# A change to a kernel

A Trainium2 kernel in Tile. Each change is traced through the code before it is run; then its result is given, and at the end why.

## The inputs

From the reference program:

~~~python
D_MODEL = 1024
BATCH = 1
SEQ = 512
DEPTH = 1
D_MIX = D_MODEL
ATTN_WIDTH = D_MIX // 2
HEAD_DIM = 64
N_HEADS = ATTN_WIDTH // HEAD_DIM
CONV_WIDTH = D_MIX - ATTN_WIDTH
CONV_GROUPS = CONV_WIDTH // HEAD_DIM
CONV_K = 31
D_IN = 3 * ATTN_WIDTH + N_HEADS + 2 * CONV_WIDTH
D_FF = int(math.ceil((8 * D_MODEL / 3) / 256) * 256)
Q_BLOCK = 128
N_MOD = 6
EPS = 1e-6
DEPTH_2 = 2
N_A_LAYERS = DEPTH_2 // 2
N_B_LAYERS = DEPTH_2 - N_A_LAYERS
M_EXPAND = 2
M_D_INNER = M_EXPAND * D_MODEL
M_HEADDIM = 64
M_HEADS = M_D_INNER // M_HEADDIM
M_GROUPS = 4
M_D_STATE = 128
M_D_CONV = 4
M_CHUNK = 128
M_CONV_DIM = M_D_INNER + 2 * M_GROUPS * M_D_STATE
M_IN_DIM = 2 * M_D_INNER + 2 * M_GROUPS * M_D_STATE + M_HEADS
SB_HEAD_DIM = 64
SB_HEADS = D_MODEL // SB_HEAD_DIM
SB_WIDTH = SB_HEADS * SB_HEAD_DIM
SB_BLOCK = 128
_drawn_inputs = setup_inputs
def setup_inputs(seed=0):
    out = dict(first_inputs(seed))
    for name, value in second_inputs(seed + 1).items():
        if name != "x":
            out[name + "_2"] = value
    return out
def setup_inputs(seed=0):
    import zlib
    import numpy as np
    out = dict(_drawn_inputs(seed))
    spreads = {}
    factors = {'conv_b': 8.0,
     'conv_ln_g': 3.706,
     'conv_ln_b': 8.0,
     'mix_pre_g': 2.847,
     'mix_post_g': 3.576,
     'ffn_pre_g': 2.721,
     'ffn_post_g': 4.053,
     'ada_b': 3.491,
     'ada_b_2': 4.789,
     'norm_g_2': 2.669,
     'm_conv_b_2': 8.0,
     'm_d_2': 11.914,
     'm_norm_g_2': 4.145,
     'kv_ada_b_2': 8.0,
     'kv_norm_g_2': 8.0}
    for name, (base, spread) in spreads.items():
        noise = np.random.default_rng([zlib.crc32(name.encode()), seed]).standard_normal(out[name].shape)
        drawn = base * np.exp(spread * noise) if base else spread * noise
        out[name] = __import__('jax').numpy.asarray(drawn.astype(out[name].dtype))
    for name, factor in factors.items():
        out[name] = (out[name] * factor).astype(out[name].dtype)
    return out
~~~

## The kernel

This version passes the check below. Parts that the changes do not touch are left out, as marked.

~~~python
from contextlib import ExitStack, nullcontext
from itertools import zip_longest
import concourse.bass as bass
import concourse.tile as tile
from concourse import mybir
from concourse._compat import with_exitstack
F32 = mybir.dt.float32
F32R = mybir.dt.float32r
I32 = mybir.dt.int32
BF16 = mybir.dt.bfloat16
AF = mybir.ActivationFunctionType
ALU = mybir.AluOpType
AX = mybir.AxisListType
P = 128
S = 512
D = 1024
NT = S // P
KD = D // P
EPS = 1e-6
NEG = -1.0e30
# ... lines 21 to 27 stand in the diff
    "attend": 15, "attend_last": 190, "ba": 100, "bb": -800, "bc": 200, "bd": 100, "be": 25, "bf": -770, "bl":
    -400, "bn": 90, "bp": -200, "br": -5, "bt": -50, "chain": 100, "colsum": 50, "conv.evac": 20, "conv.fin": 200,
    "conv.split": 0, "conv.sum": -100, "conv.tap": -800, "decay": -860, "erows": 190, "evac": -390, "evac_t": 430,
    "factor": 400, "ffn.ba": 40, "ffn.bb": -400, "ffn.bc": 200, "ffn.bd": -25, "ffn.be": 0, "ffn.bf": -25,
    "ffn.bl": 210, "ffn.bn": 100, "ffn.bp": -20, "ffn.br": 0, "ffn.colsum": 0, "ffn.evac": 400, "ffn.evac_t": -25,
    "ffn.fin": 0, "ffn.load": 25, "ffn.osplit": -770, "ffn.split": -820, "ffn.sum": -370, "fin": 400, "fox.ba":
    220, "fox.bb": 0, "fox.bc": 410, "fox.bd": -400, "fox.be": 25, "fox.bf": 70, "fox.bl": -400, "fox.bn": 400,
    "fox.bp": 0, "fox.br": 10, "fox.colsum": 50, "fox.evac": 25, "fox.evac_t": -110, "fox.fin": 90, "fox.load":
    -200, "fox.osplit": 400, "fox.split": 0, "fox.tap": 25, "gate": -180, "keys": -860, "ln": 35, "load": 170,
# ... lines 37 to 43 stand in the diff
RATE = (1, 2, 2, 4)
TAPS = (4, 9, 11, 4, 5, 4, 1, 2, 8, 3, 8, 13, 0, 5, 7, 7, 8, 18, 11, 0, 6, 0, 0, 0, 0, 0)
WARM = (5, 1, 1, 1, 4, 0, 6, 5)
AHEAD = 11
BOUNDARY = ("m0 a0 b0 m1 m2 a1 c0 n0 e0 c1 a2 r0 n1 f0 e1 r1 m3 c2 a3 n2 p0 e2 f1 c3 n3 e3 r2 l0 f2 p1 l1 r3 p2 "
            "l2 f3 p3 l3")
class Unit:
    def __init__(self, w, k0, nk, c0, nc, big=False, whole=False):
        self.src = w[k0 * P : (k0 + nk) * P, c0 : c0 + nc].rearrange("(k p) c -> p k c", p=P)
        self.nk, self.nc, self.big, self.whole = nk, nc, big, whole
        self.parts = None
class Sums:
    def __init__(self, w, k, c0, f):
        self.src = w[k * P : (k + 1) * P, c0 : c0 + D].rearrange("(k p) c -> p k c", p=P)
        self.nk, self.nc, self.f, self.k = 1, D, f, k
class Out:
    def __init__(self, b, w, ktiles, acts, big=()):
        self.b, self.acts, self.ktiles = b, acts, ktiles
        self.units = [b.add(Unit(w, k, 1, 0, D, big=i in big)) for i, k in enumerate(ktiles)]
        self.n = len(ktiles)
        self.nsplit, self.sp, self.pss, self.next = 0, {}, {}, [0] * NT
    def split(self, i):
        nc = self.b.nc
        if i // 2 not in self.sp:
            self.sp[i // 2] = self.b.big(F32R)
        sp, j, a = self.sp[i // 2], i % 2, self.acts(self.ktiles[i])
        nc.scalar.copy(sp[:, j, :], a)
        nc.vector.tensor_tensor(sp[:, 2 + j, :], a, sp[:, j, :].bitcast(F32), ALU.subtract)
        self.nsplit += 1
    def steps(self, ts, ks, ahead=0):
        def step(t, hf, i):
            b = self.b
            if t not in self.pss:
                self.pss[t] = [b.psum("pa" if t < 2 else "ps") for _ in range(2)]
            while self.nsplit <= i:
                with b.prio("osplit"):
                    self.split(self.nsplit)
            wh, wl = b.take(self.units[i])
            if self.nsplit <= min(ks[-1] + ahead, self.n - 1):
                with b.prio("osplit"):
                    self.split(self.nsplit)
            sp, j = self.sp[i // 2], i % 2
            tb, cs = slice(t * P, (t + 1) * P), slice(hf * 512, hf * 512 + 512)
            b.mm3(self.pss[t][hf], sp[:, j, tb], sp[:, 2 + j, tb], wh[:, 0, cs], wl[:, 0, cs], i == 0, i == self.n - 1)
            if t == NT - 1 and hf == 1:
                b.drop(self.units[i])
        for t in ts:
            self.next[t] = ks[-1] + 1
        return [lambda t=t, hf=hf, i=i: step(t, hf, i) for t in ts for hf in (0, 1) for i in ks]
    def last(self, t):
        return self.steps([t], range(self.next[t], self.n))
    def rest(self, i0):
        steps = []
        for i in range(i0, self.n - 4, 2):
            steps += self.steps(range(NT), (i, i + 1), 2)
        return steps + self.steps((0, 1), (self.n - 4, self.n - 3), 2)
class Body:
    def __init__(self, ctx, tc, A, out):
        self.tc, self.nc, self.A, self.out = tc, tc.nc, A, out
        pool = lambda name, bufs, **kw: ctx.enter_context(tc.tile_pool(name=name, bufs=bufs, **kw))
        self.cp = pool("cp", 1)
        self.rawp = pool("rawp", NRAW)
        self.whip = pool("whip", NRING)
        self.wlop = pool("wlop", NRING)
        self.bp = pool("bp", 2)
        self.wk = pool("wk", 12)
        self.lp = pool("lp", 13)
        self.sm = pool("sm", 24)
        self.junkp = pool("junkp", 1)
        self.ps = pool("ps", 4, space=bass.MemoryType.PSUM)
        self.dram = pool("dram", 1, space=bass.MemoryType.DRAM)
        self.uid = self.clock = 0
        self.lo_n = 0
        self.stage = ""
        self.plan, self.sums, self.rate = [], [], 1
        self.nload = self.nsplit = self.nraw = self.ring = 0
        self.mods = {}
        self.delayed, self.late = [], []
        self.summing = False
    def instructions(self):
# ... lines 124 to 140 left out
    def run(self, *lists):
        order = [((i + 0.5) / len(l), n, f) for n, l in enumerate(lists) for i, f in enumerate(l)]
        for _, _, f in sorted(order, key=lambda o: o[:2]):
            f()
            self.pump()
    def prio(self, name):
        n = PRIO.get(self.stage + "." + name, PRIO.get(name, 0))
        return self.tc.high_priority(n) if n else nullcontext()
    def at(self, name, steps):
        def f(step):
            with self.prio(name):
                step()
        return [lambda step=step: f(step) for step in steps]
    def urgent(self, f):
        with self.prio("chain"):
# ... lines 156 to 164 left out
    def psum(self, tag="ps"):
        return self.ps.tile([P, 512], F32, tag=tag, name=self.nm(tag))
    def w512(self, dt=F32):
        return self.wk.tile([P, 512], dt, tag="w512", name=self.nm("w"))
# ... lines 169 to 173 left out
    def add(self, u):
        self.plan.append(u)
# ... lines 176 to 180 left out
    def load(self, upto=None):
        while self.nload < (len(self.plan) if upto is None else upto) and self.nraw < NRAW:
# ... lines 183 to 185 left out
            with self.prio("load"):
# ... lines 187 to 190 left out
    def split(self, u):
# ... lines 192 to 194 left out
        if u.whole:
            w = self.whip.tile([P, 1024], F32, tag="whi", name=self.nm("whi"))
            self.ring += 1
            nc.scalar.copy(w[:, :n], u.raw)
# ... lines 199 to 207 left out
        nc.scalar.copy(hi[:, :n], u.raw)
# ... lines 209 to 213 left out
    def advance(self):
# ... lines 215 to 224 left out
        if isinstance(u, Sums):
            with self.prio("sum"):
                u.f(u.raw)
        else:
            with self.prio("split"):
                self.split(u)
        return True
    def pump(self):
        for d in list(self.delayed):
            d[0] -= 1
            if d[0] == 0:
                self.delayed.remove(d)
                with self.prio("fin"):
# ... lines 238 to 244 left out
    def after(self, n, f):
        self.delayed.append([n, f])
# ... lines 247 to 253 left out
    def drop(self, *us):
        self.ring -= sum(not u.big for u in us)
    def mm3(self, ps, lh, ll, rh, rl, first, last):
        mm = self.nc.tensor.matmul
        mm(ps, lhsT=lh, rhs=rh, start=first, stop=False)
        mm(ps, lhsT=lh, rhs=rl, start=False, stop=False)
        mm(ps, lhsT=ll, rhs=rh, start=False, stop=last)
    def proj_f(self, w, c0, ncol, act, evac):
        steps = []
        for u0 in range(0, ncol, 256):
            un = min(256, ncol - u0)
            kk = 4 if un > 128 else KD
            units = [self.add(Unit(w, k0, kk, c0 + u0, un)) for k0 in range(0, KD, kk)]
            for j0 in range(0, un, P):
                box = []
                def step(k, j0=j0, m=min(P, un - j0), kk=kk, un=un, u0=u0, units=units, box=box):
                    if k == 0:
                        box.append(self.psum("pa"))
# ... lines 272 to 277 left out
                    if k == KD - 1:
                        with self.prio("evac"):
                            evac((u0 + j0) // P, box[0])
                steps += [lambda k=k, f=step: f(k) for k in range(KD)]
        return steps
    def proj_32(self, w, c0, act, bias, evac):
        nc = self.nc
        u = self.add(Unit(w, 0, KD, c0, 32, whole=True))
        box = []
        def step(k0):
            if k0 == 0:
                box.append(self.psum("pa"))
# ... lines 290 to 298 left out
        def out():
            x = self.w512()
            nc.scalar.activation(x, box[0], AF.Identity, bias=bias())
            ps = self.psum()
            for c in range(NT):
                nc.tensor.transpose(ps[:, c * P : (c + 1) * P], x[:, c * P : (c + 1) * P], self.ident)
            evac(ps.rearrange("p (c k n) -> p c n k", c=NT, k=4))
        return [lambda: step(0), lambda: step(4)], out
    def proj_t(self, w, c0, act, evac, first=False):
        units = [self.add(Unit(w, k0, 2, c0, 512, big=first and k0 < 4)) for k0 in range(0, KD, 2)]
        pss = {}
        def step(t, k):
            if k == 0:
                pss[t] = self.psum("pa")
# ... lines 313 to 317 left out
            if t == NT - 1 and k % 2 == 1:
                self.drop(units[k // 2])
            if k == KD - 1:
                if first:
                    self.late.append(lambda: evac(t, pss[t]))
                else:
                    with self.prio("evac_t"):
                        evac(t, pss[t])
        if first:
            return [[lambda t=t, k=k: step(t, k) for k in range(KD)] for t in range(NT)]
        return [lambda t=t, k=k + i: step(t, k) for k in range(0, KD, 2) for t in range(NT) for i in (0, 1)]
    def consts(self):
# ... lines 330 to 337 left out
        self.own = t([P, S], BF16, "own")
        nc.vector.memset(self.own[:, : S - P], 0.0)
        nc.vector.tensor_copy(self.own[:, S - P :], self.ident)
# ... lines 341 to 360 left out
    def rows_to_cols(self, rows, name):
        nc = self.nc
        n = sum(r.shape[0] for r in rows)
        st = self.w512()
        o = 0
        for r in rows:
# ... lines 367 to 369 left out
        def f(ps=None):
            ps = self.psum() if ps is None else ps
            nc.tensor.transpose(ps[:, :n], st[:n, 0:P], self.ident[:n, :n])
            nc.vector.tensor_copy(c, ps[:, :n])
# ... lines 374 to 383 left out
    def ada_sums(self, w, c0, c, fin):
        nc = self.nc
        box = {}
        def step(k):
            def f(raw):
                if k == 0:
                    self.summing = True
                    box["a"] = self.bp.tile([P, D], F32, tag="bc", name=self.nm("acc"))
                acc, ck = box["a"], c[:, k : k + 1]
                if k == 0:
                    nc.vector.tensor_scalar(acc, raw, ck, None, ALU.mult)
                else:
                    nc.vector.scalar_tensor_tensor(acc, raw, ck, acc, ALU.mult, ALU.add)
                if k == KD - 1:
                    self.after(16, lambda: fin(acc))
            return f
        return [Sums(w, k, c0, step(k)) for k in range(KD)]
    def ada_cols(self, w, c0, c, bias, gain, name):
        nc = self.nc
        def fin(acc):
            ps = self.psum()
            with self.prio("colsum"):
# ... lines 406 to 416 left out
        return self.ada_sums(w, c0, c, fin)
    def ada_row(self, w, c0, brow, grow, c, name):
        nc = self.nc
        def fin(acc):
# ... lines 421 to 429 left out
            def row():
                ps, s = self.psum()[:, :256], self.w512()[:, :256]
                with self.prio("colsum"):
# ... lines 433 to 435 left out
                nc.scalar.copy(s, ps)
# ... lines 437 to 439 left out
                self.after(24, done)
            def done():
                if grow is not None:
                    nc.gpsimd.tensor_tensor(G, acc, G, ALU.mult)
                self.mods[name] = acc if grow is None else G
                self.summing = False
            self.after(8, bias)
            self.after(16, row)
        return self.ada_sums(w, c0, c, fin)
    def squares(self, src, scale, dst):
        junk = self.junkp.tile([P, 512], BF16, tag="junk", name=self.nm("junk"))
        self.nc.scalar.activation(junk, src, AF.Square, scale=scale, accum_out=dst)
# ... lines 452 to 462 left out
    def rsqrt(self, m, new):
        nc = self.nc
        i, y, u, mh = new(), new(), new(), new()
        steps = [
# ... lines 467 to 470 left out
        steps += 3 * [
# ... lines 472 to 475 left out
        return y, steps
    def as_row(self, c):
        ps = self.psum()
        for t in range(NT):
# ... lines 480 to 484 left out
    def block(self, t, pss, gate, norm, mod=None, h=None, keep=None):
# ... lines 486 to 489 left out
        ys, ss, rs, xn, pt = [], [], {}, [], []
        def a():
            for hf in range(2):
                if norm:
                    ss.append(self.small())
                    self.squares(pss()[hf], 1.0 / 32.0, ss[hf])
                ys.append(self.w512())
                nc.vector.tensor_tensor(ys[hf], pss()[hf], gate()[:, hs[hf]], ALU.mult)
        def b():
            rs[0] = self.small()
            return self.rstd2(*ss, rs[0]) if norm else []
        def c():
            s2 = [self.small(), self.small()]
            for hf in range(2):
                if norm:
# ... lines 505 to 508 left out
            ss[:] = s2
        def d(y=None):
            rs[1] = self.small() if y is None else y
            return self.rstd2(*ss, rs[1])
        def e():
            for i in range(2):
                xn.append(self.w512())
# ... lines 516 to 519 left out
        def r():
            for i in range(2):
                ps = self.psum("pa" if t < 2 else "ps")
                for k in range(4):
                    nc.tensor.transpose(ps[:, k * P : (k + 1) * P], xn[i][:, k * P : (k + 1) * P], self.ident)
                pt.append(ps.rearrange("p (k c) -> p k c", k=4))
        def f():
            G, Sh = (self.mods[n] for n in mod)
            y = [v.rearrange("p (k c) -> p k c", k=4) for v in xn]
            for k in range(4):
                for i in range(2):
                    g, s = G[:, 4 * i + k : 4 * i + k + 1], Sh[:, 4 * i + k : 4 * i + k + 1]
                    if i == 0:
                        nc.vector.tensor_scalar(y[i][:, k, :], pt[i][:, k, :], g, s, ALU.mult, ALU.add)
                    else:
                        nc.scalar.activation(y[i][:, k, :], pt[i][:, k, :], AF.Identity, scale=g, bias=s)
                if k == 3:
                    for i in range(2):
                        hi, lo = h()[0][i][:, :, tb], h()[1][i][:, :, tb]
                        nc.scalar.copy(hi, y[i])
                        nc.gpsimd.tensor_tensor(lo, y[i], hi.bitcast(F32), ALU.subtract)
            if keep is not None:
                for i in range(2):
                    (nc.scalar.copy, nc.vector.tensor_copy)[i](keep()[i][:, :, tb], pt[i])
        return dict(a=a, b=b, c=c, d=d, e=e, r=r, f=f)
    def boundary(self, out, gate, norm, mod, h, first, keep=None):
        nc = self.nc
        st = [self.block(t, lambda t=t: out.pss[t], gate, norm, mod, h, keep) for t in range(NT)]
        nc.scalar.activation(self.small(), self.ones[:, 0:1], AF.Sqrt, scale=0.0)
        for s in BOUNDARY.split():
            kind, t = s[0], int(s[1])
            with self.prio("b" + kind):
                if kind == "m":
                    self.run(out.last(t))
                elif kind == "p":
                    self.run(first[t])
                elif kind == "n":
                    self.side(st[t]["d"]() if t >= 0 else [], st[t + 1]["b"]() if t + 1 < NT else [])
                elif kind == "b":
                    self.side(st[t]["b"]())
                elif kind == "d":
                    self.side(st[t]["d"]())
                elif kind == "l":
                    self.late.pop(0)()
                else:
                    st[t][kind]()
    def log1p_exp(self, x, n):
        nc = self.nc
        w = self.w512()
        e, s, q, p = (w[:, i * 128 : i * 128 + n] for i in range(4))
        nc.scalar.activation(e, x, AF.Abs)
        nc.scalar.activation(e, e, AF.Exp, scale=-1.0)
        nc.vector.tensor_scalar(q, e, 2.0, None, ALU.add)
        nc.vector.reciprocal(s, q)
        nc.vector.tensor_tensor(s, s, e, ALU.mult)
        nc.vector.tensor_tensor(q, s, s, ALU.mult)
        nc.vector.tensor_scalar(p, q, 1.0 / 17.0, None, ALU.mult)
        for d in (15.0, 13.0, 11.0, 9.0, 7.0, 5.0, 3.0):
            nc.vector.scalar_tensor_tensor(p, p, 1.0 / d, q, ALU.add, ALU.mult)
        nc.vector.scalar_tensor_tensor(p, p, 1.0, s, ALU.add, ALU.mult)
        nc.vector.tensor_scalar(p, p, 2.0, None, ALU.mult)
        return p
    def stack(self, hi, lo, src, r, scale=None):
        nc = self.nc
        if scale is None:
            nc.scalar.copy(hi, src[r : r + 64, :])
            nc.vector.tensor_tensor(lo, src[r : r + 64, :], hi.bitcast(F32), ALU.subtract)
        else:
            nc.scalar.mul(hi, src[r : r + 64, :], scale)
            nc.vector.scalar_tensor_tensor(lo, src[r : r + 64, :], scale, hi.bitcast(F32), ALU.mult, ALU.subtract)
    def stack_q(self, qs, src, e):
        h, l = slice(64 * e, 64 * e + 64), slice(64 - 64 * e, 128 - 64 * e)
        self.stack(qs[h, :], qs[l, :], src, 64 * e, 0.125)
    def stack_k(self, ks, kx, src, e):
        nc = self.nc
        h, l = slice(64 * e, 64 * e + 64), slice(64 - 64 * e, 128 - 64 * e)
        self.stack(ks[h, :], ks[l, :], src, 64 * e)
        nc.scalar.copy(kx[l, :], src[64 * e : 64 * e + 64, :])
        nc.vector.tensor_copy(kx[h, :], ks[l, :].bitcast(F32))
    def qk(self, ps, qs, ks, kx, t, mask, extra=None):
        nc = self.nc
        N = (t + 1) * P
        tb = slice(t * P, N)
        nc.tensor.matmul(ps[:, :N], lhsT=qs[:, tb], rhs=ks[:, :N], start=True, stop=False)
        if mask is not None:
            nc.tensor.matmul(ps[:, tb], lhsT=self.identb, rhs=mask, start=False, stop=False)
        if extra is not None:
            nc.tensor.matmul(ps[:, :N], lhsT=extra[0], rhs=extra[1][:, :N], start=False, stop=False)
        nc.tensor.matmul(ps[:, :N], lhsT=qs[:, tb], rhs=kx[:, :N], start=False, stop=True)
    def probs(self):
        a, b, c, d, e = (self.w512() for _ in range(5))
        return [[a[:, 384:512], c[:, 0:256], a[:, 0:384], d], [b[:, 384:512], c[:, 256:512], b[:, 0:384], e]]
# ... lines 612 to 640 stand in the diff
        act = lambda: self.h
        h = self.h = self.new_h()
        got = {}
        keep = lambda n: lambda j, ps: got.__setitem__(n, ps)
        cu = []
        for k in range(KD):
            cu.append(self.add(Unit(w, k, 1, 1544 + P, 7 * P)))
        c3 = self.proj_f(w, 1544, P, act, keep("val"))
        self.sums = (self.ada_cols(A["ada_w"][0], 4 * D, self.c1, "bG2", "gG2", "G2")
                     + self.ada_cols(A["ada_w"][0], 3 * D, self.c1, "bS2", None, "S2")
                     + self.ada_row(A["ada_w"][0], 2 * D, A["ada_b"][:, 2 * D : 3 * D], A["mix_post_g"], self.c1, "g1"))
        v = []
        pv = self.proj_t(w, 1024, act, lambda t, ps: nc.scalar.copy(v[0][:, t, :], ps))
        lf = []
        def ef(ps):
            f = self.w512()[:, :32]
            f4 = f.rearrange("p (c n) -> p c n", c=NT)
            nc.vector.tensor_reduce(f4, ps[:, :, 0:8, :], AX.X, ALU.add)
            L = self.log1p_exp(f, 32)
            nc.vector.scalar_tensor_tensor(f, f, 0.0, L, ALU.min, ALU.subtract)
            lf.append(f)
        pf, f1 = self.proj_32(w, 1536, act, lambda: self.b_f, ef)
        X, Y, Q = [], [], []
        for i in range(4):
            def eq(j, ps):
                X.append(self.big(F32R))
                if not Y:
                    Y.append(self.big(F32R))
                for e in (0, 1):
                    self.stack_q(X[-1][:, e, :], ps, e)
            def ek(j, ps, i=i):
                for e in (0, 1):
                    self.stack_k(X[-1][:, 2 + e, :], Y[0][:, 2 * (i % 2) + e, :], ps, e)
            self.rate = RATE[i]
            Q.append((self.proj_f(w, i * P, P, act, eq), self.proj_f(w, 512 + i * P, P, act, ek)))
        self.rate = 1
        y, at = [], []
        out = Out(self, A["w_o"][0], list(range(8)),
                  lambda k: at[0][:, k, :] if k < 4 else y[0][:, k - 4, :], big=range(4))
        assert not self.sums
        yield
        taps, ptaps = [], []
        def sigmoid(gate):
            sg = self.w512()
            nc.scalar.activation(sg, gate, AF.Sigmoid)
            return sg
        def conv(ct, val, sg):
            u = us[:, ct, :]
            nc.vector.tensor_tensor(u, val, sg, ALU.mult)
            def tap(d):
                wc = self.conv_w[:, (30 - d) * 4 + ct : (30 - d) * 4 + ct + 1]
                acc = yc[:, ct, d:]
                def f():
                    with self.prio("tap"):
                        g()
                def g():
                    if d == 0:
                        nc.scalar.activation(acc, u, AF.Identity, scale=wc, bias=self.v_conv_b[:, ct : ct + 1])
                    elif d <= NTAP[ct - 1]:
                        nc.vector.scalar_tensor_tensor(acc, u[:, : S - d], wc, acc, ALU.mult, ALU.add)
                    else:
                        p = self.w512()[:, : S - d]
                        nc.scalar.mul(p, u[:, : S - d], wc)
                        nc.gpsimd.tensor_tensor(acc, acc, p, ALU.add)
                return f
            tap(0)()
            return [tap(d) for d in range(1, 31)]
        def some(l, n):
            r, l[:n] = l[:n], []
            return r
        self.stage = "start"
        self.startup()
        acc = [self.psum("pa" if j < 3 else "ps") for j in range(7)]
        tp = []
        for k in range(KD):
            wh, wl = self.take(cu[k])
            self.drop(cu[k])
            if k == KD - 1:
                yc, us = self.big(), self.big()
                y.append(yc)
# ... lines 721 to 728 left out
            for i, (j, a, b) in enumerate(prods):
# ... lines 730 to 738 left out
                if k == KD - 1 and i >= 14 and j in (3, 4, 5, 6):
                    sg = sigmoid(acc[j])
                    if j > 3:
                        tp.append(conv(j - 3, acc[j - 4], sg))
# ... lines 743 to 756 left out
        v.append(self.big())
        self.run(pv, some(taps, TAPS[2]), some(ptaps, TAPS[3]))
# ... lines 759 to 761 left out
        def f2():
            ps = self.psum()
            for c in range(NT):
# ... lines 765 to 775 left out
        at.append(self.big())
        pr = {}
        def scores(i):
            pr[i] = Ps, rs, ri = self.probs(), self.small(8), self.small(8)
            def step(t, e):
                N = (t + 1) * P
                hh = 2 * i + e
                ps = self.psum()
# ... lines 784 to 786 left out
                nc.vector.reduce_max(nm, ps[:, :N], AX.X, negate=True)
                nc.scalar.activation(Ps[e][t], ps[:, :N], AF.Exp, bias=nm,
                                     accum_out=rs[:, 2 * t + e : 2 * t + e + 1])
                if t == NT - 1 and e == 1:
                    nc.vector.reciprocal(ri, rs)
            return [lambda t=t, e=e: step(t, e) for t in range(NT) for e in (0, 1)]
        def attend(i, tag="pa"):
            def done(ps):
                row = self.psum()
                for t in range(NT):
                    for e in (0, 1):
                        nc.tensor.matmul(row[64 * e : 64 * e + 64, t * P : (t + 1) * P], rhs=self.ident,
                                         lhsT=pr[i][2][:, 2 * t + e : 2 * t + e + 1].to_broadcast([P, 64]),
                                         start=True, stop=True)
                R = self.w512()
                nc.scalar.copy(R, row)
                nc.vector.tensor_tensor(at[0][:, i, :], ps, R, ALU.mult)
            return self.pv(lambda: pr[i][0], v[0], i * P, done, tag)
        main = [q for i in range(1, 4) for q in Q[i]]
        box = {}
        def mean():
# ... lines 808 to 811 left out
            mu = self.psum()
# ... lines 813 to 822 left out
        def factor():
            ps, m = self.psum(), self.small(4)
            with self.prio("colsum"):
                for t in range(NT):
                    self.colsum(ps[:, t : t + 1], [box["sq", 3][:, t * P : (t + 1) * P]])
            nc.vector.tensor_scalar(m, ps[:, 0:NT], 1.0 / 512.0, EPS, ALU.mult, ALU.add)
            r, steps = self.rsqrt(m, lambda: self.small(4))
            self.side(steps)
            box["r"] = self.w512()
            nc.scalar.copy(box["r"], self.as_row(r))
# ... lines 833 to 843 left out
        self.run(out.steps((0, 1), (0, 1)), self.at("attend_last", attend(2, "ps")), some(taps, TAPS[20]),
                 some(ptaps, TAPS[21]))
        self.run(out.steps((0, 1), (2,)), self.at("scores_last", scores(3)) + idle, taps, ptaps)
        self.run(self.at("attend_last", attend(3, "ps")), self.at("ln", ln[:6]))
        self.run(out.steps((0, 1), (3,)) + out.steps((2, 3), range(4)), self.at("ln", ln[6:]))
        self.run(out.steps((0, 1), (4, 5)))
        self.h = self.new_h()
        self.boundary(out, lambda: self.mods["g1"], True, ("G2", "S2"), act, self.first["ffn"])
    def ffn(self):
# ... lines 853 to 856 left out
        g, gt, box = [], {}, {}
# ... lines 858 to 861 left out
        def eut(t, ps):
            nc.vector.tensor_tensor(gt[t], ps, gt[t], ALU.mult)
            pt = self.psum()
            for j in range(4):
                nc.tensor.transpose(pt[:, j * P : (j + 1) * P], gt[t][:, j * P : (j + 1) * P], self.ident)
            nc.scalar.copy(g[0][:, :, t * P : (t + 1) * P], pt.rearrange("p (j c) -> p j c", j=4))
# ... lines 868 to 875 left out
        for u0 in range(512, F, 256):
# ... lines 877 to 880 left out
            def eu(j, ps, gs=gs, u0=u0):
                i = u0 // P + j
                if i // 4 == len(g):
                    g.append(self.big())
# ... lines 885 to 890 left out
        g.append(self.big())
# ... lines 892 to 895 left out
        self.boundary(out, lambda: self.mods["g2"], True, ("Gm", "Sm"), act, self.first["mamba"])
    def mamba(self):
# ... lines 898 to 905 left out
            def f(t, ps):
                if t == 0:
                    z[g] = self.big()
                nc.scalar.activation(z[g][:, t, :], ps, AF.Silu)
            return f
        def conv(idx, dst):
            def f(j, ps):
                i = idx + j
                cv = self.w512()
                nc.scalar.activation(cv, ps, AF.Identity, scale=mw()[:, 72 + i : 73 + i], bias=mb()[:, i : i + 1])
                for d in (1, 2, 3):
                    m = (3 - d) * 24 + i
                    nc.vector.scalar_tensor_tensor(cv[:, d:], ps[:, : S - d], mw()[:, m : m + 1], cv[:, d:],
                                                   ALU.mult, ALU.add)
                nc.scalar.activation(dst(j), cv, AF.Silu)
            return f
        def dst(g):
            def f(j):
                if j == 0:
                    xsT[g] = self.big()
                return xsT[g][:, j, :]
            return f
        def pxbc(g):
            return (self.proj_f(w, 4096 + g * P, P, act, conv(16 + g, lambda j: BC[0][:, 2 * (g % 2), :]))
                    + self.proj_f(w, 4608 + g * P, P, act, conv(20 + g, lambda j: BC[0][:, 2 * (g % 2) + 1, :]))
                    + self.proj_f(w, 2048 + g * 512, 512, act, conv(4 * g, dst(g))))
        self.first["mamba"] = self.proj_t(w, 0, act, ez(0), first=True)
        QT = []
        def edt(ps):
            qt = self.w512().rearrange("p (n k) -> p n k", n=4)
            QT.append(qt)
            dt = self.w512()[:, :P]
            nc.vector.tensor_reduce(dt.rearrange("p (c n) -> p c n", c=NT), ps, AX.X, ALU.add)
# ... lines 939 to 947 left out
        for g in range(1, 4):
            main.append((self.proj_t(w, (g - 1) * 512, act, ez(g - 1)) if g > 1 else []) + pxbc(g))
        main.append(self.proj_t(w, 3 * 512, act, ez(3)))
# ... lines 951 to 953 left out
        self.stage = "mamba"
        BC.append(self.big())
        self.run(pdt)
        cum = self.w512()[:32, :]
        cumd = self.dram.tile([1, 32 * S], F32, name="cumd", tag="cumd")
# ... lines 959 to 961 left out
        def dt2():
            a = self.w512()[:, :P]
            v4 = lambda ap: ap.rearrange("p (c k) -> p c k", c=NT)
            nc.vector.scalar_tensor_tensor(v4(a), v4(QT[0][:, 0, :]), -1.0,
                                           an.unsqueeze(1).to_broadcast([P, NT, 32]), ALU.mult, ALU.mult)
            ps = self.psum()
# ... lines 968 to 974 left out
        def dt3():
            ps = self.psum()
            for c in range(NT):
                nc.tensor.transpose(ps[:32, c * P : (c + 1) * P], QT[0][:, 1, 32 * c : 32 * c + 32], self.ident)
            nc.scalar.copy(cum, ps[:32, :])
# ... lines 980 to 989 left out
        def ssd(g):
# ... lines 991 to 994 left out
            cs_ = [slice(c * P, (c + 1) * P) for c in range(NT)]
            def scores():
                ps = self.psum()
# ... lines 998 to 1000 left out
                nc.scalar.copy(box["sc"], ps)
            def parts(a, hi, lo):
                nc.scalar.copy(hi, a)
                nc.gpsimd.tensor_tensor(lo, a, hi.bitcast(F32), ALU.subtract)
            def bt():
                ps = self.psum()
# ... lines 1007 to 1009 left out
                nc.scalar.copy(t[:, 0, :384], ps[:, :384])
# ... lines 1011 to 1014 left out
            def rows(i):
                box["M", i] = self.big()
                nc.sync.dma_start(box["M", i].rearrange("p a b -> p (a b)"),
                                  cumd[0:1, (2 * g + i) * 4 * S : (2 * g + i + 1) * 4 * S].partition_broadcast(P))
            def decay(i):
                hh = 8 * g + i
                m = box["M", i // 4][:, i % 4, :]
                m4 = m.rearrange("p (c k) -> p c k", c=NT)
                nc.gpsimd.affine_select(out=m4, in_=m4, pattern=[[0, NT], [1, P]], base=0, channel_multiplier=-1,
# ... lines 1024 to 1028 left out
            def xs(c):
                if c == 0:
                    box["y"] = self.big()
                ps = self.psum()
# ... lines 1033 to 1038 left out
                if c < NT - 1:
# ... lines 1040 to 1043 left out
            def diag(c):
                py = self.psum()
# ... lines 1046 to 1051 left out
            def off(c):
                po = self.psum()
                t = box["CB"]
                self.mm3(po, t[:, 2, cs_[c]], t[:, 3, cs_[c]], *box["sp", c - 1], True, True)
                yo = self.w512()
                nc.vector.tensor_tensor(r3(yo), r3(po), q(2, c), ALU.mult)
                y = box["y"][:, c, :]
                nc.gpsimd.tensor_tensor(y, y, yo, ALU.add)
            def state(c):
                pu = self.psum()
# ... lines 1062 to 1065 left out
                if c == 0:
                    nc.scalar.copy(new, pu)
# ... lines 1068 to 1072 left out
            def gate(c):
                if c == 0:
                    box["ss"] = self.small(4)
                y = box["y"][:, c, :]
                nc.vector.tensor_tensor(y, y, z[g][:, c, :], ALU.mult)
                self.squares(y, 512.0 ** -0.5, box["ss"][:, c : c + 1])
            def factor():
                m = self.small(4)
                nc.vector.tensor_scalar(m, box["ss"], EPS, None, ALU.add)
                box["r"], steps = self.rsqrt(m, lambda: self.small(4))
                self.side(steps)
                yT.append(self.big())
            def norm(c):
                y = box["y"][:, c, :]
                nc.vector.scalar_tensor_tensor(y, y, box["r"][:, c : c + 1], box["ng"], ALU.mult, ALU.mult)
            def trans(c):
                y = box["y"][:, c, :]
                ps = self.psum()
                for j in range(4):
                    nc.tensor.transpose(ps[:, j * P : (j + 1) * P], y[:, j * P : (j + 1) * P], self.ident)
                nc.scalar.copy(yT[g][:, :, cs_[c]], ps.rearrange("p (j c) -> p j c", j=4))
            L = lambda f, *a: self.at(f.__name__, [lambda: f(*a)])[0]
            s = [L(rows, 0), L(rows, 1), L(scores), L(bt), L(xs, 0)] + [L(decay, i) for i in range(8)]
            s.insert(-2, L(state, 0))
            for c in range(NT):
                if c + 1 < NT:
                    s += [L(xs, c + 1)]
                s += [L(diag, c)]
                if c > 0:
                    s += [L(off, c)]
                if 0 < c < NT - 1:
                    s += [L(state, c)]
            e = [L(gate, c) for c in range(NT)] + [L(factor), L(norm, 0)]
            for c in range(NT):
                e += ([L(norm, c + 1)] if c + 1 < NT else []) + [L(trans, c)]
# ... lines 1108 to 1113 left out
        self.run(out.steps((0, 1), range(4)), e)
        self.run(out.steps((2, 3), range(4), 2))
# ... lines 1116 to 1118 left out
        self.boundary(out, lambda: self.mods["gm"], False, ("Gk", "Sk"), act, self.first["sb"], lambda: self.xnT)
    def sb(self):
# ... lines 1121 to 1124 left out
        def ev(hf):
            def f(t, ps):
                if t == 0:
                    vs.append(self.big())
                nc.scalar.copy(vs[hf][:, t, :], ps)
            return f
        def ek(j, ps):
            if j % 4 == 0:
                ks.append(self.big())
            nc.scalar.copy(ks[j // 4][:, j % 4, :], ps)
        self.first["sb"] = self.proj_t(kw, 1024, act, ev(0), first=True)
# ... lines 1136 to 1139 left out
        for i in range(8):
# ... lines 1141 to 1147 left out
            Q.append((self.proj_f(qw, i * P, P, act, eq), self.proj_f(qw, D + i * P, P, act, ez)))
# ... lines 1149 to 1151 left out
        self.stage = "sb"
        self.run(pv1)
        h4 = [[None, None], [None, None]]
        def mod(k):
# ... lines 1156 to 1165 left out
        self.run(pk[32:], self.at("mod", [lambda k=k: mod(k) for k in range(KD)]))
        self.h = h4
        pr = {}
        def scores(i):
            Ps = pr[i] = self.probs()
            def step(t, e):
                N = (t + 1) * P
                ps = self.psum()
                self.qk(ps, X[i][:, e, :], X[i][:, 2 + e, :], Y[0][:, 2 * (i % 2) + e, :], t, None)
                pr_, R = Ps[e][t], self.w512()
                nc.scalar.activation(R[:, :N], ps[:, :N], AF.Sigmoid, scale=-1.0)
                nc.scalar.activation(pr_, ps[:, :N], AF.Sigmoid)
                nc.vector.tensor_tensor_scan(R[:, 0:N][:, ::-1], R[:, 0:N][:, ::-1], self.own[:, S - N : S][:, ::-1], 0.0,
                                             ALU.mult, ALU.max)
                nc.gpsimd.tensor_tensor(pr_[:, : N - 1], pr_[:, : N - 1], R[:, 1:N], ALU.mult)
                nc.gpsimd.memset(pr_[:, N - 1 : N], 0.0)
            return [lambda t=t, e=e: step(t, e) for t in range(NT) for e in (0, 1)]
        def attend(i, tag="pa"):
            def done(ps):
                if i % 4 == 0:
                    ots.append(self.big())
                nc.vector.tensor_tensor(ots[i // 4][:, i % 4, :], ps, zt[i], ALU.mult)
            return self.pv(lambda: pr[i], vs[i // 4], i % 4 * P, done, tag)
        def keys(i):
            def step(e):
                if e == 0:
                    X.append(self.big(F32R))
                    if not Y:
                        Y.append(self.big(F32R))
# ... lines 1195 to 1200 left out
        self.run(out.steps((0, 1), (0, 1)), self.at("attend_last", attend(6)))
        self.run(out.steps((0, 1), (2, 3)), self.at("scores_last", scores(7)))
        self.run(out.steps((0, 1), (4, 5)), self.at("attend_last", attend(7, "ps")))
# ... lines 1204 to 1220 left out
        self.run(out.steps((0,), (6, 7)))
        end(0)
        self.run(out.steps((1,), (6, 7)))
        end(1)
        self.run(out.steps((2,), range(8)))
        end(2)
        self.run(out.steps((3,), range(8)))
        end(3)
    def startup(self):
        nc, A, cp = self.nc, self.A, self.cp
        rows = lambda ap: ap.rearrange("a (n p) -> (a n) p", p=P)
        aw, ab = A["ada_w"][0], A["ada_b"]
        st = self.w512()
        nc.sync.dma_start(st[0:8, 0:P], rows(A["c"]))
        nc.scalar.dma_start(st[8:24, 0:P], rows(ab[:, 0 : 2 * D]))
        sg = self.w512()
        nc.scalar.dma_start(sg[0:8, 0:P], rows(A["mix_pre_g"]))
        for t in range(NT):
            nc.sync.dma_start(self.x[:, t, :], A["x"][0, t * P : (t + 1) * P, :])
        self.consts()
        def warm(i):
            if WARM[i]:
                ps = self.psum()
# ... lines 1244 to 1255 left out
        cw, self.conv_step = self.rows_to_cols([A["conv_w"][0].rearrange("t (n p) -> (t n) p", p=P), rows(A["conv_b"])], "cw")
        self.conv_w, self.v_conv_b = cw[:, 0:124], cw[:, 124:128]
        warm(0)
        ps = self.psum()
# ... lines 1260 to 1267 left out
        ss = [self.small(4), self.small(4)]
        for t in range(NT):
            if t == 1:
                ps = self.psum()
                nc.tensor.transpose(ps[:, 0:8], sg[:8, 0:P], self.ident[:8, :8])
                nc.vector.tensor_copy(v0[:, 16:24], ps[:, 0:8])
            self.squares(self.x[:, t, 0:512], 1.0 / 32.0, ss[0][:, t : t + 1])
            nc.vector.scalar_tensor_tensor(self.w512(), self.x[:, t, 512:1024], 1.0 / 1024.0, self.x[:, t, 512:1024],
                                           ALU.mult, ALU.mult, accum_out=ss[1][:, t : t + 1])
            if t == NT - 1:
                r = self.first_rstd(*ss)
            for i in range(2):
                ps = self.psum("pa" if t % 2 else "ps")
# ... lines 1281 to 1283 left out
                (nc.vector.tensor_copy, nc.scalar.copy)[i](xT[i][:, :, t * P : (t + 1) * P],
                                                           ps.rearrange("p (k c) -> p k c", k=4))
            warm(1 + t)
        sums = self.psum("pa")
# ... lines 1288 to 1296 left out
        nc.scalar.copy(R, Rp)
# ... lines 1298 to 1351 left out
    def vectors(self):
        nc, A, cp = self.nc, self.A, self.cp
        rows = lambda ap: ap.rearrange("a (n p) -> (a n) p", p=P)
        ab, b2, kb = A["ada_b"], A["ada_b_2"], A["kv_ada_b_2"].unsqueeze(0)
        cr, f0 = self.rows_to_cols([rows(A["conv_ln_g"]), rows(A["conv_ln_b"]), rows(A["m_conv_b_2"]), rows(A["c_2"])], "vec")
        self.m_conv_w, f1 = self.rows_to_cols([A["m_conv_w_2"][0].rearrange("t (n p) -> (t n) p", p=P)], "m_conv_w")
        bg, f2 = self.rows_to_cols([rows(ab[:, 3 * D : 5 * D]), rows(A["ffn_pre_g"]), rows(b2[0:1, 0 : 2 * D]),
                                    rows(A["norm_g_2"]), rows(b2[1:2, 0 : 2 * D]), rows(kb),
                                    rows(A["kv_norm_g_2"].unsqueeze(0))], "bg")
# ... lines 1361 to 1374 left out
    def build(self):
        cp = self.cp
        self.x = cp.tile([P, NT, D], F32, name="x", tag="x")
# ... lines 1378 to 1380 left out
        stages = [self.fox(), self.ffn(), self.mamba(), self.sb()]
# ... lines 1382 to 1394 left out
_OUT = (1, S, D)
# ... lines 1396 to 1410 left out
~~~

## The check

Each version is built for the chip and then run in the instruction-level simulator with its race detector on. The run must end, and the outputs must be finite and agree with the reference within bounds. A version can fail by a data race, a semaphore race, a deadlock, NaN or inf, wrong values, a read of memory that it has not written, or a refusal by the build. The simulator fills memory that was never written with NaN and refuses most reads of bytes that still belong to an earlier tile. Tile gives a tile its slot at its first write; tiles of one tag take their slots in the order in which the code first writes them, while other ready work may be reordered; a deadlock over slots is found when the kernel is built.

## Change 1, to the kernel above

~~~diff
--- before.py
+++ after.py
@@ -21,7 +21,7 @@
 NRAW = 4
 NRING = 4
 DMA_STEPS = (5, 12)
-LAG = 4
+LAG = 2
 LO = {"conv": (1, 3), "fox": (1, 2), "ffn": (0, 1), "mamba": (0, 1), "sb": (0, 1), "start": (2, 3)}
 NTAP = (30, 30, 0, 0)
 PRIO = {
@@ -37,7 +37,7 @@
     "mamba.ba": -230, "mamba.bb": -60, "mamba.bc": 40, "mamba.bd": 200, "mamba.be": 100, "mamba.bf": -400,
     "mamba.bl": -200, "mamba.bn": 0, "mamba.bp": 0, "mamba.br": 0, "mamba.colsum": 65, "mamba.evac": 160,
     "mamba.evac_t": -25, "mamba.fin": -50, "mamba.load": -360, "mamba.osplit": -100, "mamba.split": 25,
-    "mamba.sum": -410, "mod": -55, "norm": 50, "off": -10, "osplit": -100, "rows": 200, "sb.evac": 400, "sb.fin":
+    "mamba.sum": -410, "mod": -55, "norm": 50, "off": -10, "osplit": -100, "pv": 40, "rows": 200, "sb.evac": 400, "sb.fin":
     -90, "sb.load": 0, "sb.osplit": 50, "sb.split": -410, "sb.sum": 5, "sb_attend": -10, "scores_last": 350,
     "split": -25, "state": 420, "sum": -70, "trans": -15, "xs": -15
 }
@@ -612,29 +612,32 @@
     def pv(self, Ps, v, c0, done, tag="pa"):
         nc = self.nc
         box, pts = {}, {}
+        def dst(s, e):
+            if s == 2:
+                if "two" not in box:
+                    box["two"] = self.w512()
+                return box["two"][:, 256 * e : 256 * e + 256]
+            key = (s == 0, e)
+            if key not in box:
+                box[key] = self.w512()
+            return box[key][:, 384:] if s == 3 else box[key][:, : S - s * P]
         def trans(s, e):
-            if s == 0 and e == 0:
-                box["po"] = self.psum(tag)
             N = S - s * P
             ps = self.psum()
             for t in range(s, NT):
                 nc.tensor.transpose(ps[:, (t - s) * P : (t - s + 1) * P], Ps()[e][t][:, s * P : (s + 1) * P], self.ident)
-            pts[s, e] = self.w512()
-            (nc.scalar.copy, nc.vector.tensor_copy)[e](pts[s, e][:, :N], ps[:, :N])
-        def mms(s):
-            for e in (0, 1):
-                c = c0 + 64 * e
-                nc.tensor.matmul(box["po"][64 * e : 64 * e + 64, s * P :], lhsT=v[:, s, c : c + 64],
-                                 rhs=pts[s, e][:, : S - s * P], start=s == 0, stop=s == NT - 1)
-        steps = []
-        for i in range(8 + LAG):
-            def f(i=i):
-                if i < 8:
-                    trans(i // 2, i % 2)
-                if i >= LAG and (i - LAG) % 2:
-                    mms((i - LAG) // 2)
-            steps.append(f)
-        return steps + [lambda: done(box["po"])]
+            pts[s, e] = dst(s, e)
+            (nc.scalar.copy, nc.vector.tensor_copy)[e](pts[s, e], ps[:, :N])
+        def mms():
+            box["po"] = self.psum(tag)
+            with self.prio("pv"):
+                for s in range(NT):
+                    for e in (0, 1):
+                        c = c0 + 64 * e
+                        nc.tensor.matmul(box["po"][64 * e : 64 * e + 64, s * P :], lhsT=v[:, s, c : c + 64],
+                                         rhs=pts[s, e], start=s == 0, stop=s == NT - 1)
+        steps = [lambda s=s, e=e: trans(s, e) for s in reversed(range(NT)) for e in (0, 1)]
+        return steps + [lambda: None] * LAG + [mms, lambda: done(box["po"])]
     def fox(self):
         nc, A = self.nc, self.A
         w = A["w_in"][0]
~~~

### Trace

1. The hunks in order.
   - `LAG` goes from 4 to 2.
   - `PRIO` gains `"pv": 40`.
   - `pv` gains `dst(s, e)`, which packs the transposed probabilities into shared `w512` tiles.
   - `trans` no longer asks for `box["po"]`, and writes `pts[s, e]` whole.
   - `mms()` now takes the `po` bank (tag `pa` or `ps`) and issues all eight matmuls.
   - The step list becomes eight `trans` in reversed s, `LAG` empty steps, `mms`, then `done`.

2. Slices in `dst`.
   - s=3 (N=128): key `(False, e)`, a new tile, columns 384:512, width 128.
   - s=2 (N=256): the tile `two`, columns 0:256 for e=0 and 256:512 for e=1.
   - s=1 (N=384): key `(False, e)` exists from s=3, columns 0:384, disjoint from 384:512.
   - s=0 (N=512): key `(True, e)`, a new tile, columns 0:512.
   - Every width equals `ps[:, :N]`, and every byte read as `rhs` was written by the copy of the same `(s, e)`. Five tiles replace eight. No overlap and no unwritten read.

3. Accumulation in `mms`.
   - For s=0 both e write columns 0:512 with `start=True`. e=0 covers partitions 0-63 and e=1 covers 64-127.
   - The Trainium skill's PSUM page says a starting matmul clears bits over the bank in the quadrants it writes, so e=1 clears quadrants 2 and 3 only and e=0's bits stay.
   - s=1, 2, 3 then add onto columns 128:, 256: and 384:, with stop at s=3. This is the old s order, so the sums keep their values.
   - The operands are SBUF fp32 tiles and a PSUM output, legal for TensorE. ScalarE and VectorE do the copies out of PSUM, also legal.

4. Can `w512` (12 slots) run out? During `attend(i)`, `probs(i)` holds 5 tiles and the packed tiles 3 before s=0. The `(0,0)` tile makes 9. The transposes of `(0,0)` finish with `a` and `d`, so `(0,1)` brings about 8. Beside that, `scores(i+1)` first writes `a`, `b`, `c` early and `d`, `e` at its last two steps. That can come near 12, and part of the neighbouring work is not printed. The releases of `probs(i)` need only transposes and PSUM copies. This place remains tight but shows no cycle.

5. When is `po` first written? Formerly `trans(0, 0)` named the tile and `mms(0)` wrote it at i=5 of 13 steps, position 5.5/13 = 0.423. Now the list has 8+2+1+1 = 12 steps and `mms` is index 10, position 10.5/12 = 0.875. `run` sorts by `(i + 0.5) / len(l)`. The tag has 4 slots: `pool("ps", 4, ...)`.

6. Which calls put `attend` beside long-lived `pa` banks? In fox, `attend(2, "ps")` and `attend(3, "ps")` use the other tag. In sb the printed line is `self.run(out.steps((0, 1), (0, 1)), self.at("attend_last", attend(6)))`, where `attend(i, tag="pa")` takes its default. `Out.steps` asks for `b.psum("pa" if t < 2 else "ps")` twice per t, so t=0 and t=1 need four `pa` banks.

7. The eight steps of `out.steps((0,1),(0,1))` go t, hf, i. First writes:
   - `pss[0][0]` at step 0, position 0.0625.
   - `pss[0][1]` at step 2, 0.3125.
   - `pss[1][0]` at step 4, 0.5625.
   - `pss[1][1]` at step 6, 0.8125.
   - `po` of `attend(6)` at 0.875.
   
   In code order `po` is therefore the fifth `pa` tile, after all four accumulators.

8. Five tiles on four slots also existed before; does that count contradict the passing version? There the order was `pss[0][0]`, `pss[0][1]`, `po` (0.423), `pss[1][0]`, `pss[1][1]`. `po` held the third slot. `pss[1][1]` waited, while the remaining `mms` and `done` of attend, ready and independent of it, could be scheduled, and they freed `po`. The old code closes for that reason.

9. In the new order, can one of the four accumulators be released before `po` gets its slot? `pss[0]` and `pss[1]` still take `out.steps((0, 1), (2, 3))`, `(4, 5)` and then `out.steps((0,), (6, 7))` before `end(0)`. Step i=6 needs the split of activation 6. `done` of `attend(6)` writes it: `ots[i // 4][:, i % 4, :]`, that is `ots[1][:, 2, :]`, from `po`. The lambda giving `out` its activations is left out, but the `ots` tiles are written by these `done` calls in key-tile order and step 6 follows them.

10. The cycle: `po` waits for a `pa` slot; all four slots belong to `pss[0]` and `pss[1]`; their last matmuls need attend(6)'s product; that product needs `po`. Reordering cannot help, since tiles of one tag are first written in code order and `po` stands behind `pss[1][1]`. The new `pv` priority changes nothing in that order.

11. Remaining places. `attend(7, "ps")` uses the other tag, whose banks for t=2, 3 start only later. Earlier attends on `pa` sit beside projections whose banks are evacuated at their last k, and `po` is now held for a shorter time, so those ease.

12. Weighing: slices, sums and flags hold, and `w512` is tight without a proven fault. The `pa` cycle at `attend(6)` follows from printed constants and holds on every schedule. The forecast is that the build reports a slot deadlock before any run.

Verdict before the run: it deadlocks (chance of passing: 5 in 100).

### Result

The version deadlocked.

~~~text
DeadlockException: Deadlock detected!
Tile pa_2164_11553 (needed by I-11554, InstMatmult from kernel.py::637) is waiting for a slot of tag 'pa' of pool 'ps' (bufs=4); all of that tag's slots are held by pa_2146_11480, pa_2147_11481, pa_2160_11535, pa_2161_11536.
Tile w_2169_11570 (needed by I-11668, InstActivation from kernel.py::1180) is waiting for a slot of tag 'w512' of pool 'wk' (bufs=12); all of that tag's slots are held by w_2091_11246, w_2136_11452, w_2144_11475, w_2151_11495, w_2154_11506, w_2159_11533, w_2163_11545, w_2165_11566, w_2166_11567, w_2167_11568, w_2168_11569, w_2186_11666.
If the tiles on a line above must be live at the same time, raise bufs= for their tag or give some of them another tag.
  line 1410, in kernel: with tile.TileContext(nc) as tc:
~~~

## Trying a fix

Steps 7 to 10 of the trace found it: `pa_2164_11553`, needed by the matmul at line 637, is `po` of `attend(6)`, and the four `pa` holders are `pss[0]` and `pss[1]`. The second line follows from it: likely five packed tiles stay held because `mms` is stuck. The bank must come from another tag.

~~~diff
--- before.py
+++ after.py
@@ -1202,5 +1202,5 @@
             self.run(Q[i + 1][0], self.at("sb_attend", attend(i - 1)) if i else [], self.at("keys", keys(i + 1)))
             self.run(Q[i + 1][1], self.at("sb_scores", scores(i)))
-        self.run(out.steps((0, 1), (0, 1)), self.at("attend_last", attend(6)))
+        self.run(out.steps((0, 1), (0, 1)), self.at("attend_last", attend(6, "ps")))
         self.run(out.steps((0, 1), (2, 3)), self.at("scores_last", scores(7)))
         self.run(out.steps((0, 1), (4, 5)), self.at("attend_last", attend(7, "ps")))
~~~

With `po` under `ps`, the `pa` tag carries only the four accumulators here. The other `ps` tiles beside it are transposes freed by copies, and the accumulators of t=2 and t=3 start later. `mms` then frees the packed tiles and `w512` moves on. Fox already calls `attend(2, "ps")` beside the same steps. The risk is a second fault further on, in the unprinted tail of `sb` or in the tight twelve `w512` slots during `attend(7, "ps")`; it looks small. Chance of passing: 87 in 100.

The patched version passed the check.

The run confirms that `attend(6, "ps")` lets the build finish and the check pass; the patched version was not run on a chip. The patch cures the fault and keeps the whole change. It gives up one of the four `ps` banks while `po` is live. "The bank must come from another tag" is too strong: an earlier first write of `po`, ahead of `pss[1][1]`, would also break the cycle. The printed lines show no other place to mend.

## Why change 1 failed

The rule that decides the case is in the account of Tile under "The check": tiles of one tag are first written in code order. A tile behind others of its tag can therefore get no slot while those hold all of them, however ready its own work is. Before the change, the first write of `po` at 5.5/13 = 0.423 stood ahead of the accumulators of t=1, and `done` freed its slot for the last of them.

On a chip. The build stops while the instructions are being ordered, so no program exists and nothing reaches a chip.

The trace in hindsight. The forecast before the run was right, and by the true cause. Steps 7 to 10 decided it, and their positions hold on a recount.

Step 4 is incomplete. It says "The releases of `probs(i)` need only transposes and PSUM copies" but leaves out that the packed tiles are released only after `mms`, so `w512` also fills once `po` waits.

Step 9 rested on a left-out line, the activation map of `out` in `sb`; the deadlock supports it. Step 11's "so those ease" is not shown by either result: the patched version passes, which says only that those places do not fail.

To carry over. When a change delays the first write of a tile, recompute its position among the tiles of the same tag. Then check that the tiles ahead of it do not fill every slot of the tag while each of them is held until a result that the delayed tile must produce.
